# A change to a kernel

A Trainium2 kernel in raw Bass. Each change is traced through the code before it is run; then its result is given, and at the end why.

## The inputs

From the reference program:

~~~python
D_MODEL = 1024
BATCH = 1
SEQ = 256
DEPTH = 1
GRID_W = 64
CTX_LEN = 256
N_BRANCH = 3
BRANCH_WIDTH = D_MODEL // 2
POOL_WINDOWS = (2, 4, 8, 16)
POOL_GROUPS = len(POOL_WINDOWS)
POOL_GROUP_DIM = BRANCH_WIDTH // POOL_GROUPS
DIFF_HEAD_DIM = 64
DIFF_HEADS = BRANCH_WIDTH // (2 * DIFF_HEAD_DIM)
DIFF_V_DIM = 2 * DIFF_HEAD_DIM
DIFF_QK_WIDTH = DIFF_HEADS * 2 * DIFF_HEAD_DIM
DIFF_V_WIDTH = DIFF_HEADS * DIFF_V_DIM
ROPE_AXIS_FREQS = DIFF_HEAD_DIM // 4
ROPE_THETA = 10000.0
Q_BLOCK = 128
RWKV_HEAD = 64
RWKV_HEADS = BRANCH_WIDTH // RWKV_HEAD
RWKV_WIDTH = RWKV_HEADS * RWKV_HEAD
DECAY_LORA = 64
AAA_LORA = 64
GATE_LORA = 128
RWKV_SPLITS = (RWKV_WIDTH, RWKV_WIDTH, RWKV_WIDTH, 2 * DECAY_LORA, 2 * AAA_LORA, GATE_LORA)
RWKV_IN = 3 * RWKV_WIDTH + 2 * DECAY_LORA + 2 * AAA_LORA + GATE_LORA
IN_SPLITS = (BRANCH_WIDTH, DIFF_QK_WIDTH, DIFF_QK_WIDTH, DIFF_V_WIDTH, RWKV_IN, N_BRANCH * D_MODEL)
N_GROUPS = 4
EXPERTS_PER_GROUP = 8
TOP_K = 2
N_MOD = 6
def setup_inputs(seed=0):
    out = dict(first_inputs(seed))
    for name, value in second_inputs(seed + 1).items():
        if name != "x":
            out[name + "_2"] = value
    return out
def setup_inputs(seed=0):
    import zlib
    import numpy as np
    out = dict(_drawn_inputs(seed))
    spreads = {}
    factors = {'norm1_g': 2.801,
     'pool_scale': 2.903,
     'q_norm_g': 6.383,
     'k_norm_g': 5.819,
     'lambda_qk': 8.0,
     'subln_g': 4.424,
     'decay_w2': 4.473,
     'aaa_a2': 3.102,
     'k_k': 3.183,
     'gn_w': 6.814,
     'gn_b': 7.977,
     'mla_q_norm_2': 8.0,
     'mla_kv_norm_2': 8.0,
     'na_rel_bias_2': 28.394,
     'swa_sinks_2': 56.404}
    for name, (base, spread) in spreads.items():
        noise = np.random.default_rng([zlib.crc32(name.encode()), seed]).standard_normal(out[name].shape)
        drawn = base * np.exp(spread * noise) if base else spread * noise
        out[name] = jnp.asarray(drawn.astype(out[name].dtype))
    for name, factor in factors.items():
        out[name] = (out[name] * factor).astype(out[name].dtype)
    return out
~~~

## The kernel

This version passes the check below. Parts that the changes do not touch are left out, as marked.

~~~python
import math
from contextlib import ExitStack
import numpy as np
import concourse.bass as bass
from concourse import mybir
F32 = mybir.dt.float32
U32 = mybir.dt.uint32
I32 = mybir.dt.int32
ALU = mybir.AluOpType
ACT = mybir.ActivationFunctionType
AX = mybir.AxisListType.X
P = 128
D = 1024
KD = D // P
SEQ = 256
CTX = 256
# ... lines 17 to 36 left out
UPT = TILE // P
# ... lines 38 to 72 left out
        before = a < b if d == 0 else a > b
        upto = a <= b if d == 0 else a >= b
        after = a > b if d == 0 else a < b
# ... lines 76 to 101 left out
PARAM_WIDTHS = [
    ("c1", 16), ("c2", 16), ("b_ada", 96), ("mod_b0", 96), ("mod_b1", 96), ("norm1_g", 8), ("norm2_g", 8),
# ... lines 104 to 111 left out
N_ADA = 48 * KD
# ... lines 113 to 121 left out
ADA = N_ADA // UPT
N_TILES = PRE + POST
for _n in (N_ADA, N_QKVP, N_RW, N_MERGE, N_OUT, N_EVEN, N_FFN, N_ODD):
    assert _n % UPT == 0
# ... lines 126 to 130 left out
        self.full, self.back, self.chain = full, back, chain
# ... lines 132 to 151 left out
    def does(self, ins):
        ins.then_inc(self.chain, 1)
        self.n_chain += 1
        self.eng.wait_ge(self.chain, self.at("chain_" + self.name, self.n_chain))
    def signals(self, ins, name):
        sem = self.named(name)
        ins.then_inc(sem, 1)
        self.own[name] = self.own.get(name, 0) + 1
        self.eng.wait_ge(sem, self.at(name, self.own[name]))
def build(nc, dram, out):
    with ExitStack() as ctx:
# ... lines 163 to 165 left out
        def S(name):
            if name not in sems:
                sems[name] = ctx.enter_context(nc.semaphore(name))
            return sems[name]
# ... lines 170 to 176 left out
        mod2a = sb("mod2a", 96)
        mod2b = sb("mod2b", 96)
# ... lines 179 to 192 left out
        banks = [ctx.enter_context(nc.psum_tensor(f"bank{i}", [P, 512], F32)) for i in range(8)]
        H = Ht[:, :].rearrange("p (k t) -> p k t", k=KD)
        A = At[:, :].rearrange("p (k t) -> p k t", k=KD)
# ... lines 196 to 198 left out
        def Q(name, i=0, n=1):
            o, w = PARAM_AT[name]
            return par[:, o + i:o + i + n]
# ... lines 202 to 211 left out
        back = {n: S(f"{n}_gave_back") for n in ("act", "dve")}
# ... lines 213 to 227 left out
        cond2 = A[:, 4, 0:CTX].rearrange("p (k n) -> p k n", k=KD)
# ... lines 229 to 253 left out
        for d, spans in enumerate((((15360, 2048), (19456, 1280)), ((20736, 2048), (22784, 2560)))):
            o, o2 = spans[0][0], spans[1][0]
            SC[d] = dict(
# ... lines 257 to 312 left out
        qk_sq = region(ATT + 3072, 1024, "p (x t) -> p x t", x=2)
        rs2 = region(ATT, 1024, "p (x t) -> p x t", x=2)
        pads = [region(ATT + 1024 + 288 * x, 288) for x in range(4)]
        dstd = region(ATT + 5120, 1024, "p (h t) -> p h t", h=4)
        RKs = region(19456, 1024, "p (j t) -> p j t", j=4)
        bon = region(10240, 256)
        rtmp = region(ATT2, 256)
        cnt_c, swa_c = region(16640, 1024), region(5120, 512)
        def ktvt(d):
# ... lines 322 to 327 stand in the diff
                        nm=small[:, MX + 8 * (u % 4):MX + 8 * (u % 4) + 2],
                        den=small[:, MX + 8 * (u % 4) + 2:MX + 8 * (u % 4) + 4],
                        inv=small[:, MX + 8 * (u % 4) + 4:MX + 8 * (u % 4) + 6],
                        aux=small[:, MX + 8 * (u % 4) + 6:MX + 8 * (u % 4) + 8])
        def pair(u, base, qk, nk, pv, to, bias=None, sink=None, comb=False, need=()):
            return dict(work(u, base), qk=qk, nk=nk, pv=pv, out=to, bias=bias, sink=sink, comb=comb, need=need)
        HALF = (slice(0, 64), slice(64, 128))
        def diff_pairs():
            out = []
            for h in range(4):
                for qt in range(2):
                    qs = slice(qt * P, (qt + 1) * P)
                    out.append(pair(len(out), ATT, [(q_in[r, h, qs], k_in[r, h, :]) for r in HALF], T,
                                    [lambda x, h=h: v_in[:, x, h * P:(h + 1) * P]], w1a[:, h, qs], comb=True))
            return out
# ... lines 343 to 383 left out
        def _(pe):
            st = {"n": 0, "rr": 0, "unit": 0, "loop": None, "banks": 8, "full": full, "back": back, "ring": ring_full, "free": tile_free}
            gave = {"act": 0, "dve": 0}
# ... lines 387 to 400 left out
            def done(j, last):
# ... lines 402 to 404 left out
                gave[reader] += 1
                last_user[b] = (reader, gave[reader])
                reads[reader].append((banks[b], st["n"]))
            def drained(*who):
                for w in who or ("act", "dve"):
                    if gave[w]:
                        pe.wait_ge(st["back"][w], at("back_" + w, gave[w]))
            def unit(n=1):
                u = st["unit"]
                t, o = divmod(u, UPT)
                assert o + n <= UPT
# ... lines 416 to 430 left out
            def modulation_out():
                pe.wait_ge(back["act"], st["rows"])
                j = job("dve")
                for c in range(4):
                    last = nc.tensor.transpose(banks[j[0]][:, c * P:(c + 1) * P], rs_t[:, c * P:(c + 1) * P], ident)
                done(j, last)
            def modulation(x, of, cond, flush=True):
                if x and x % KD == 0 and flush:
                    modulation_out()
                if x == of:
                    return
                k = x % KD
                if k == 0:
                    st["mod"] = job("act", own=True)
                b = banks[st["mod"][0]]
                ws = unit(UPT)
                for g in range(4):
                    last = mm(b[32 * g:32 * g + 32, :], cond[:, k, :], ws[:, g * 512:(g + 1) * 512],
                              k == 0, k == KD - 1)
                if k < KD - 1:
                    last.then_inc(full, 1)
                    st["n"] += 1
                else:
                    done(st["mod"], last)
                    st["rows"] = gave["act"]
            def transposes_in(src, cols, name):
                marks[name] = dict(gave)
# ... lines 458 to 464 left out
            def norm(name, sq, cols):
                marks[name] = dict(gave)
# ... lines 467 to 481 left out
                marks["spread_" + name] = gave["dve"]
# ... lines 483 to 487 left out
                        if normed and m == 0:
                            pe.wait_ge(S("normed_" + normed), k + 1)
                        last = mm(banks[j[0]][:, 0:n], unit(), A[:, k, cols], k == 0, k == KD - 1)
                    done(j, last)
            def project_tok(reader, src=A):
                w = [unit(4) for _ in range(KD)]
                st["free"][-2] = st["free"][-1] = st["n"] + 4
                for i in range(4):
                    j = job(reader)
# ... lines 497 to 503 stand in the diff
                for u in range(n + 3):
                    if u < n:
                        it = pairs[u]
                        for sem, count in it["need"]:
                            pe.wait_ge(S(sem), count)
                        js = [job("act"), job("act")]
                        last = [None, None]
                        for c in range(0, it["nk"], SEQ):
                            for x in range(2):
                                l, r = it["qk"][x]
                                biased = it["bias"] is not None and c == CTX
                                last[x] = mm(banks[js[x][0]][:, c:c + SEQ], l, r[:, c:c + SEQ], True, not biased)
                        if it["bias"] is not None:
                            for x in range(2):
                                o, far = it["bias"][x]
                                last[x] = mm(banks[js[x][0]][:, o:o + far.shape[1]], ident, far, False, True)
                        for x in range(2):
                            done(js[x], last[x])
                        scored[name].append(([reads["act"][-2], reads["act"][-1]], gave["act"]))
                    if 0 <= u - 2 < n:
                        it = pairs[u - 2]
                        for x in range(len(it["pv"])):
                            pe.wait_ge(S("prob_" + name), len(it["pv"]) * (u - 2) + x + 1)
                            j = job("act")
                            for c in range(it["nk"] // P):
                                last = nc.tensor.transpose(banks[j[0]][:, c * P:(c + 1) * P],
                                                           it["p"][x][:, c * P:(c + 1) * P], ident)
                            done(j, last)
                        turned[u - 2] = gave["act"]
                    if 0 <= u - 3 < n:
                        it = pairs[u - 3]
                        pe.wait_ge(back["act"], turned[u - 3])
                        j = job("dve")
                        nk = it["nk"] // P
                        rows = HALF if len(it["pv"]) == 2 else (slice(0, P),)
                        for c in range(nk):
                            for x in range(len(it["pv"])):
# ... lines 541 to 546 stand in the diff
                    j = job("dve")
                    for k in range(KD):
                        last = mm(banks[j[0]][:, 0:n], unit(), src(k), k == 0, k == KD - 1)
                    done(j, last)
            def ffn(n, name, normed):
                marks[name] = dict(gave)
                for f in range(FT):
                    for reader in ("act", "dve"):
                        j = job(reader)
                        for k in range(KD):
# ... lines 557 to 561 left out
                marks["res_" + name] = dict(gave)
# ... lines 563 to 571 left out
            pe.wait_ge(S("silu_c"), 1)
            st["banks"] = 7
            for x in range(KD):
                modulation(x, ADA, cond1)
            modulation_out()
            st["banks"] = 8
            pe.wait_ge(S("tables_in"), 16)
            marks["proj1"] = dict(gave)
# ... lines 580 to 591 left out
            marks["qk_rooted"], marks["keys_rooted"] = rooted, keys_rooted
# ... lines 593 to 599 left out
            for x in range(8):
# ... lines 601 to 605 left out
                rooted.append(gave["act"])
                for y in (KD + 2 * x, KD + 2 * x + 1):
                    modulation(y, ADA, cond1, flush=y > KD)
# ... lines 609 to 611 left out
                j = job("dve")
                last = mm(banks[j[0]][:, 0:SEQ], C("perm64"), src, True, True)
                done(j, last)
                if x >= 4:
                    jt = x - 4
                    pe.wait_ge(S("kk_sq"), jt + 1)
                    j = job("act")
                    last = mm(banks[j[0]][:, :], blk, e1 if jt % 2 == 0 else e2, True, True)
                    done(j, last)
# ... lines 621 to 635 stand in the diff
            marks["lora"] = dict(gave)
            for x in range(8):
                d, jt = divmod(x, 4)
                for wname, src in (("w2", u_w), ("a2", u_a)):
                    j = job("act")
                    last = mm(banks[j[0]][:, :], sw1[wname][64 * d:64 * d + 64, jt * P:(jt + 1) * P],
                              src[64 * d:64 * d + 64, :], True, True)
                    done(j, last)
            for jt in range(4):
# ... lines 645 to 662 stand in the diff
                two = 128 if lat else 64
                def ar(d, jt, c):
                    x = 4 * d + jt
                    return ARL[:, x, c - 4, :] if lat else ARC[:, x, c, :]
                tk = lambda c: slice(c * CH, (c + 1) * CH)
                ready = {}
                marks["step", step] = dict(gave)
                for d in range(2):
                    c = cs[d]
# ... lines 672 to 689 left out
                    ready[d] = dict(gave)
                for level in range(5):
                    for d in range(2):
# ... lines 693 to 695 left out
                        if level > 0:
# ... lines 697 to 700 left out
                            done(j, last)
                        if level < 4:
                            j = job("act")
                            b = banks[j[0]][:, :].rearrange("p (j n) -> p j n", j=4)
                            for jt in range(4):
                                mk = w["BM"][:, jt, 0:64] if level == 0 else w["MA"][:, jt, 0:64]
                                ak = w["Ad"][:, jt, :] if level == 0 else w["MA"][:, jt, 64:128]
                                if level < 3:
                                    quad(b[:, jt, 0:64], ak, mk)
# ... lines 710 to 717 stand in the diff
                    j = job("act")
                    b = banks[j[0]][:, :].rearrange("p (j n) -> p j n", j=4)
                    for jt in range(4):
                        quad(b[:, jt, 0:64], w["Ao"][:, jt, :], w["Pt"][:, jt, :])
                        last = quad(b[:, jt, 64:128], w["Pt"][:, jt, :], id2)
                    done(j, last)
                    ready[d] = dict(gave)
                for d in range(2):
                    w = SC[d]
                    pe.wait_ge(back["act"], ready[d]["act"])
                    j = job("dve")
                    b = banks[j[0]][:, 0:256].rearrange("p (j n) -> p j n", j=4)
                    for jt in range(4):
# ... lines 731 to 737 stand in the diff
                    if step:
                        pe.wait_ge(S("state_ready"), 2 * (step - 1) + d + 1)
                    j = job("act")
                    b = banks[j[0]][:, 0:256].rearrange("p (j n) -> p j n", j=4)
                    for jt in range(4):
                        for hh in range(2):
                            h = slice(64 * hh, 64 * hh + 64)
                            if step:
                                mm(b[h, jt, :], ar(d, jt, c)[h, 0:64], w["state"][h, jt, :], True, False)
                            last = mm(b[h, jt, :], w["KM"][h, jt, 0:64], w["vt"][h, jt, :], not step, True)
                    done(j, last)
                    ready_x[d] = gave["act"]
                for d in range(2):
# ... lines 751 to 758 left out
                    ready_u[d] = gave["act"]
                for d in range(2):
# ... lines 761 to 769 left out
                                mm(b[h, jt, :], w["BM"][h, jt, 64:128], w["Uu"][h, jt, :], False, False)
                                last = mm(b[h, jt, :], w["KM"][h, jt, 64:128], w["vt"][h, jt, :], False, True)
                        done(j, last)
                    if step < NCH - 1:
                        j = job("dve")
                        b = banks[j[0]][:, 0:256].rearrange("p (j n) -> p j n", j=4)
                        for jt in range(4):
                            for hh in range(2):
                                h = slice(64 * hh, 64 * hh + 64)
# ... lines 779 to 786 stand in the diff
                b = banks[j[0]][:, :].rearrange("p (j c n) -> p j c n", j=2, c=4)
                for j2 in range(2):
                    for c in range(4):
                        last = quad(b[:, j2, c, :], ysum[:, c, 2 * half + j2, :], id2)
                done(j, last)
            for jt in range(4):
                j = job("dve")
                last = mm(banks[j[0]][:, 0:SEQ], blk, rk_t[:, jt, :], True, True)
                done(j, last)
            phase(3)
            marks["merge"] = dict(gave)
# ... lines 798 to 874 left out
            marks["gathered"] = dict(gave)
            drained()
            n_rounds = rounds(pe)
            outer = (dict(st), dict(gave))
            st.update(n=PER["n"], unit=0, rr=0, full=full_x, back=back_x, ring=ring_x, free=free_x)
            gave.update(act=PER["act"], dve=PER["dve"])
            for x, who in enumerate(ORDER):
                last_user[x % 8] = (who, ORDER[:x + 1].count(who))
            with nc.tensor.Fori(0, n_rounds) as it:
# ... lines 884 to 897 left out
                marks["expert"] = dict(gave)
                drained("act")
                two_experts("act", hte, 2)
                pe.wait_ge(st["back"]["dve"], at("back_dve", marks["expert"]["dve"]))
                scatter(0)
                two_experts("dve", hte, 2)
                product = gave["dve"]
# ... lines 905 to 910 left out
                turned = gave["act"]
# ... lines 912 to 921 left out
            assert st["n"] == 2 * PER["n"] and len(free_x) == BODY
            assert all(gave[w] == 2 * PER[w] for w in gave)
            st.update(outer[0])
            gave.update(outer[1])
# ... lines 926 to 942 left out
            marks["proj2"] = dict(gave)
# ... lines 944 to 948 left out
            marks["mla"] = dict(gave)
# ... lines 950 to 968 left out
            up = dict(gave)
# ... lines 970 to 984 left out
            attention("even", even_pairs())
# ... lines 986 to 990 left out
            marks["proj3"] = dict(gave)
# ... lines 992 to 1009 left out
            attention("swa", swa_pairs())
# ... lines 1011 to 1023 left out
            assert st["unit"] == N_TILES * UPT, (st["unit"] / UPT, N_TILES)
        @block.scalar
        def _(act):
# ... lines 1027 to 1034 left out
            def norm(name, sq, cols, after=None, lead=0):
                n = cols.stop - cols.start
                for k in range(KD):
                    if after:
                        act.wait_ge(back["dve"], marks[after]["dve"] + k + 1)
# ... lines 1040 to 1042 left out
            def modulate(name, cols, shift):
                for k in range(KD):
                    if name != "n1" and k < KD - 1:
                        act.wait_ge(S("scaled_" + name), k + 1)
                    elif name != "n1":
                        act.wait_ge(back["dve"], marks["spread_" + name])
                    for x in ((0, 1) if cols.start == 0 else (0,)):
                        seg = LAT if x == 0 else slice(0, CTX)
                        sc = coef[:, 2 * k + x:2 * k + x + 1] if shift is not None else Q("final_norm", k)
                        bias = shift[:, 2 * k + x:2 * k + x + 1] if shift is not None else 0.0
                        ins = f(A[:, k, seg], A[:, k, seg], ACT.Identity, bias=bias, scale=sc)
                        if x == 1 or cols.start != 0:
                            a.signals(ins, "normed_" + name)
            def copies(n, dst, scale=1.0):
                for x in range(n):
                    b = a.take()
                    o = dst(x)
                    a.given(f(o, view(b, o), ACT.Copy, scale=scale))
            def view(b, o):
                n = o.free_size()
                v = b[:, 0:n]
# ... lines 1064 to 1070 stand in the diff
                        it = pairs[u]
                        for x in range(2):
                            act.wait_ge(S("max_" + name), 2 * u + x + 1)
                            if x == 0 and it["sink"] is not None:
                                f(it["aux"], it["aux"], ACT.Exp)
                            b = a.take()
                            a.given(f(it["p"][x][:, 0:it["nk"]], b[:, 0:it["nk"]], ACT.Exp, bias=it["nm"][:, x:x + 1],
                                      accum_out=it["den"][:, x:x + 1]))
                    if 0 <= u - 2 < n:
                        it = pairs[u - 2]
# ... lines 1081 to 1089 stand in the diff
                    a.given(f(rs_t[:, :], b[:, :], ACT.Copy))
            copies(KD, lambda k: H[:, k, :])
            act.wait_ge(back["act"], a.n_back)
            norm("n1", sq_t, slice(0, T))
            act.dma_start(sw[:, 0:SW1_W], dram["sw1"]).then_inc(S("small_in"), 16)
            act.dma_start(region(16640, 1280), dram["cnt"]).then_inc(S("counts_in"), 16)
            act.wait_ge(back["dve"], marks["spread_n1"])
            modulation(KD - 1)
            act.wait_ge(S("coef_n1"), 1)
            modulate("n1", slice(0, T), mod1[:, 0:16])
# ... lines 1100 to 1105 left out
            for x in range(8):
# ... lines 1107 to 1110 left out
                act.wait_ge(back["act"], a.n_back)
                a.signals(f(qk_sq[:, x % 2, 0:n], src, ACT.Square), "qk_sq")
                b = a.take()
                a.gives(f(rs2[:, x % 2, 0:n], b[:, 0:n], ACT.Sqrt, bias=eps_c[:, 2:3] if x < 4 else eps_c[:, 0:1],
                          scale=1.0 if x < 4 else 1.0 / 64))
                modulation(KD + 2 * x + 1)
                if x >= 4:
                    jt = x - 4
                    if jt >= 2:
# ... lines 1120 to 1127 stand in the diff
                a.gives(f(dstd[:, h, :], b[:, 0:SEQ], ACT.Sqrt,
                          bias=eps_c[:, 0:1], scale=1.0 / P))
            barrier(a, "", 1)
# ... lines 1131 to 1138 stand in the diff
                    a.given(f(dst[:, x, :], b[:, :], ACT.Sigmoid, bias=Q(bias, x)))
            for jt in range(4):
                b = a.take()
                a.given(f(g_out[:, jt, :], b[:, 0:SEQ], ACT.Copy))
            for x in range(8):
                act.wait_ge(S("cumulated"), x + 1)
                f(dch[:, x, :], tots[:, x, :], ACT.Exp, scale=LOG_DECAY)
                f(e1, cumt, ACT.Exp, scale=LOG_DECAY)
                f(e2, e4, ACT.Exp, scale=LOG_DECAY)
                a.signals(f(e3, cumt, ACT.Exp, scale=-LOG_DECAY), "exps")
# ... lines 1149 to 1155 stand in the diff
                    a.given(f(ktvt(d), b[:, :], ACT.Copy))
                for level in range(4):
                    for d in range(2):
# ... lines 1159 to 1170 stand in the diff
                        a.given(f(SC[d][key], b, ACT.Copy))
            act.wait_ge(S("y_var"), 1)
            a.signals(f(small[:, GNC:GNC + 16], small[:, GNC:GNC + 16], ACT.Sqrt, bias=eps_c[:, 1:2], scale=1.0 / 64),
                      "y_std")
            barrier(a, "", 3)
            for i in range(3 * KD):
                if i >= 6:
                    act.wait_ge(S("branch_mixed"), i - 5)
                b = a.take()
# ... lines 1180 to 1200 left out
            with nc.scalar.Fori(0, n_rounds) as it:
                a.it, a.step = it, {"full": PER["n"], "back_act": PER["act"], "back_dve": PER["dve"]}
                b = a.take()
                a.given(f(sgl, b[:, :], ACT.Silu))
# ... lines 1205 to 1221 left out
            modulate("n3", slice(0, T), mod2a[:, 0:16])
# ... lines 1223 to 1244 left out
            attention("even", even_pairs())
            barrier(a, "", 9)
            norm("n4", sq_b, slice(0, T), after="res_n4")
            modulate("n4", slice(0, T), mod2a[:, 48:64])
            def ffn(n, name):
                for g in range(FT):
                    if g >= 2:
                        act.wait_ge(back["dve"], marks[name]["dve"] + g - 1)
                    b = a.take()
                    a.given(f(sgf[:, g % 2, 0:n], b[:, 0:n], ACT.Silu))
# ... lines 1255 to 1257 left out
            modulate("n5", slice(0, T), mod2b[:, 0:16])
# ... lines 1259 to 1262 left out
            attention("swa", swa_pairs())
            norm("n6", sq_b, LAT, after="res_n6")
            modulate("n6", LAT, mod2b[:, 48:64])
# ... lines 1266 to 1276 left out
        def _(dve):
# ... lines 1278 to 1288 left out
            def modulation(x, m, bias):
                if x and x % KD == 0:
                    g = slice(32 * (x // KD - 1), 32 * (x // KD))
                    b = v.take()[:, :].rearrange("p (c g r) -> p c g r", c=4, g=4)[:, :, :, 0:2]
                    mv_, bv = (z[:, g].rearrange("p (g c x) -> p c g x", c=4, g=4) for z in (m, bias))
                    v.given(tt(mv_, b, bv, ADD))
            def norm(name, cols, m, part, g=None):
# ... lines 1296 to 1305 left out
                dve.wait_ge(back["act"], marks[name]["act"] + 1)
# ... lines 1307 to 1309 left out
                if late:
                    for k in range(KD):
                        ins = tt(A[:, k, cols], H[:, k, cols], spread[:, 0:n], MUL)
                    v.gives(ins)
                    modulation(KD, mod1, Q("b_ada", 0, 96))
                    dve.wait_ge(back["dve"], v.n_back)
                    coefficients()
                    v.signals(V.memset(small[:, LM + 5:LM + 6], 0.0), "coef_n1")
                    return
                for k in range(KD):
                    ins = tt(A[:, k, cols], H[:, k, cols], spread[:, 0:n], MUL)
                    if k < KD - 1:
# ... lines 1322 to 1334 stand in the diff
                        for x, (b, count) in enumerate(scored[name][u][0]):
                            dve.wait_ge(full, count)
                            ins = V.tensor_reduce(nm[:, x:x + 1], b[:, 0:nk], AX, MAX, negate=True)
                            if it["sink"] is None:
                                ins.then_inc(S("max_" + name), 1)
                        if it["sink"] is not None:
                            of = lambda z: z.rearrange("p (g j) -> p j g", g=2)[:, it["sink"], :]
                            v.does(ins)
                            v.does(tt(nm, nm, of(negsink), ALU.min))
                            tt(it["aux"], nm, of(negsink), SUB).then_inc(S("max_" + name), 2)
                    if 0 <= u - 1 < n:
                        it = pairs[u - 1]
                        nk, p, inv = it["nk"], it["p"], it["inv"]
                        dve.wait_ge(back["act"], scored[name][u - 1][1])
                        if it["sink"] is not None:
                            v.does(tt(it["den"], it["den"], it["aux"], ADD))
                        v.does(V.reciprocal(inv, it["den"]))
                        if it["comb"]:
                            v.does(tt(inv[:, 1:2], inv[:, 1:2], neglam, MUL))
                            v.does(ts(p[1], p[1], inv[:, 1:2], None, MUL))
                            stt(out=p[0], in0=p[0], scalar=inv[:, 0:1], in1=p[1], op0=MUL, op1=ADD)\
                                .then_inc(S("prob_" + name), 1)
                        else:
                            for x in range(2):
                                ts(p[x][:, 0:nk], p[x][:, 0:nk], inv[:, x:x + 1], None, MUL)\
                                    .then_inc(S("prob_" + name), 1)
                dve.wait_ge(back["dve"], v.n_back)
# ... lines 1362 to 1369 left out
            norm("n1", slice(0, T), mod1, 1, Q("norm1_g", 0, 8))
# ... lines 1371 to 1374 left out
            for g, w in enumerate(POOL_WINDOWS):
                dve.wait_ge(back["act"], marks["proj1"]["act"] + g + 1)
# ... lines 1377 to 1391 left out
            for g in range(4):
                b = v.take()
                v.given(ts(pool_out[:, g, :], b[:, 0:SEQ], Q("pool_scale", g), None, MUL))
# ... lines 1395 to 1402 left out
            v.does(tt(c0t, Q("mu0", 0, 15), Q("mu1", 0, 15), ADD))
            v.does(ts(c0t, c0t, -1.0, 1.0, MUL, ADD))
            def keys_squared(jt):
                e = e1 if jt % 2 == 0 else e2
                v.does(ts(KK[:, jt, :], u_k[:, jt, :], Q("k_k", jt), None, MUL))
                v.signals(tt(e, KK[:, jt, :], KK[:, jt, :], MUL), "kk_sq")
            def unit_keys(jt):
                dve.wait_ge(back["act"], marks["keys_rooted"][jt])
# ... lines 1411 to 1414 left out
            def shift(m):
# ... lines 1416 to 1426 left out
                v.does(stt(out=ds[:, :, 1:SEQ], in0=ss[:, :, 0:SEQ - 1], scalar=Q("mu0", m), in1=ds[:, :, 1:SEQ],
                           op0=MUL, op1=ADD))
                v.gives(stt(out=ds[:, :, 0:SEQ - 1], in0=ss[:, :, 1:SEQ], scalar=Q("mu1", m),
                            in1=ds[:, :, 0:SEQ - 1], op0=MUL, op1=ADD))
            for x in range(8):
# ... lines 1432 to 1435 left out
                dve.wait_ge(back["act"], marks["qk_rooted"][x])
                v.does(V.reciprocal(r, r))
                v.signals(stt(out=src, in0=src, scalar=Q("q_norm_g" if x < 4 else "k_norm_g"), in1=r,
                              op0=MUL, op1=MUL), "qk_normed")
                if x == 4:
                    modulation(2 * KD, mod1, Q("b_ada", 0, 96))
                if x >= 4:
                    keys_squared(x - 4)
                shift(2 * x)
                rotate(lat, C("cos64"), C("sin64"), pads[2][:, 0:SEQ], "rotated")
                if x >= 5:
                    unit_keys(x - 5)
                if 2 * x + 1 < NRW:
# ... lines 1449 to 1464 stand in the diff
                r = RKs[:, jt, :]
                v.does(tt(r, AG[:, jt, LAT], AG[:, 4 + jt, LAT], ADD))
                v.does(ts(r, r, Q("k_a", jt), oneka[:, jt:jt + 1], MUL, ADD))
                v.does(ts(r, r, oneka[:, jt:jt + 1], None, ADD))
                v.does(tt(r, r, u_k[:, jt, LAT], MUL))
                v.does(stt(out=r, in0=r, scalar=Q("r_k", jt), in1=u_r[:, jt, :], op0=MUL, op1=MUL))
            for x in range(8):
                d, jt = divmod(x, 4)
                lw, ag = LW[:, x, :], AG[:, x, :]
# ... lines 1474 to 1482 left out
                v.does(ts(lw, ag, Q("k_a", jt), oneka[:, jt:jt + 1], MUL, ADD))
                v.does(tt(lw, lw, u_k[:, jt, :], MUL))
                v.does(tt(ag, ag, KK[:, jt, :], MUL))
                dve.wait_ge(S("exps"), x + 1)
                kk = KK[:, jt, :].rearrange("p (c n) -> p c n", c=NCH)
                ee = e2.rearrange("p (c n) -> p c n", c=NCH)
                stt(out=ARC[:, x, :, :], in0=ee[:, 0:4, :], scalar=-1.0, in1=kk[:, 0:4, :], op0=MUL, op1=MUL)
                stt(out=ARL[:, x, :, 0:64], in0=ee[:, 4:8, :], scalar=-1.0, in1=kk[:, 4:8, :], op0=MUL, op1=MUL)
                tt(ARL[:, x, :, 64:128], e1[:, LAT].rearrange("p (c n) -> p c n", c=4),
                   u_r[:, jt, :].rearrange("p (c n) -> p c n", c=4), MUL)
# ... lines 1493 to 1509 stand in the diff
                two = 128 if lat else 64
                bc = lambda mk: mk.unsqueeze(1).broadcast_to((P, 4, mk.shape[1]))
                j4 = lambda b, n=512: b[:, 0:n].rearrange("p (j n) -> p j n", j=4)
                for d in range(2):
                    w = SC[d]
                    b = v.take()
                    v.gives(tt(w["BM"][:, :, 0:two], j4(b)[:, :, 0:two], bc(C(f"mB{d}")[:, 0:two]), MUL))
                    tt(w["Pt"], w["BM"][:, :, 0:64], bc(C("eye64")), ADD)
                    b = v.take()
                    v.given(tt(w["KM"][:, :, 0:two], j4(b)[:, :, 0:two], bc(C(f"mK{d}")[:, 0:two]), MUL))
                    b = v.take()
                    tt(w["Ad"], j4(b, 256), bc(C(f"mA{d}")[:, 0:64]), MUL)
                    tt(w["Ao"], j4(b, 256), bc(C(f"mA{d}")[:, 64:128]), MUL)
                    v.given(V.tensor_copy(w["bt"], b[:, 256:512].rearrange("p (j n) -> p j n", j=4)))
                dve.wait_ge(back["dve"], v.n_back)
                for level in range(1, 6):
# ... lines 1526 to 1533 stand in the diff
                        b = v.take()
                        y = ysum[:, c - 4, :, :]
                        if step < 6:
                            v.gives(V.tensor_copy(y, j4(b, 256)))
                        else:
                            v.gives(tt(y, y, j4(b, 256), ADD))
                    if step < NCH - 1:
                        b = v.take()
                        dd = dch[:, 4 * d:4 * d + 4, c].unsqueeze(2).broadcast_to((P, 4, 64))
                        if step:
                            v.gives(tt(w["state"], w["state"], j4(b, 256), ADD))
                            v.signals(tt(w["state"], w["state"], dd, MUL), "state_ready")
# ... lines 1546 to 1552 stand in the diff
            v.does(V.tensor_reduce(mean, y16, AX, ADD))
            v.does(ts(mean, mean, 1.0 / 64, None, MUL))
            v.does(tt(y16, y16, b16(mean), SUB))
            v.does(tt(ysq, y16, y16, MUL))
            v.signals(V.tensor_reduce(var, ysq, AX, ADD), "y_var")
            dve.wait_ge(S("y_std"), 1)
            v.does(V.reciprocal(var, var))
            v.signals(tt(y16, y16, b16(var), MUL), "y_normed")
            for half in range(2):
                b = v.take()[:, :].rearrange("p (j t) -> p j t", j=2)
                for x in range(2):
                    jt = 2 * half + x
                    ins = ts(rwo[:, jt, :], b[:, x, :], Q("gn_w", jt), Q("gn_b", jt), MUL, ADD)
# ... lines 1566 to 1572 left out
            for m in range(KD):
                for n in range(3):
                    i = 3 * m + n
                    b = v.take()
                    dve.wait_ge(back["act"], marks["merge"]["act"] + i + 1)
# ... lines 1578 to 1600 left out
            norm("n2", LAT, mod1, 4, Q("norm2_g", 0, 8))
# ... lines 1602 to 1689 left out
            dve.wait_ge(back["act"], marks["gathered"]["act"])
# ... lines 1691 to 1698 left out
            with nc.vector.Fori(0, n_rounds) as it:
# ... lines 1700 to 1704 left out
                dve.wait_ge(back_x["act"], v.at("back_act", marks["expert"]["act"] + 1))
# ... lines 1706 to 1727 left out
            norm("n3", slice(0, T), mod2a, 1)
# ... lines 1729 to 1733 left out
            dve.wait_ge(back["act"], marks["mla"]["act"] + 1)
            v.does(V.reciprocal(rq[:, :], rq[:, :]))
            for x in range(2):
                v.signals(stt(out=pq[:, x, :], in0=pq[:, x, :], scalar=Q("mla_q_norm", x), in1=rq[:, :],
                              op0=MUL, op1=MUL), "mla_normed")
            dve.wait_ge(back["act"], marks["mla"]["act"] + 2)
            v.does(V.reciprocal(rk, rk))
            v.signals(stt(out=ckv, in0=ckv, scalar=Q("mla_kv_norm"), in1=rk, op0=MUL, op1=MUL), "mla_normed")
# ... lines 1742 to 1752 left out
            attention("even", even_pairs())
            barrier(v, "", 9)
            residual(mod2a, 2, slice(0, T))
            norm("n4", slice(0, T), mod2a, 4)
            def ffn(n, name, m):
                for g in range(FT):
                    b = v.take()
                    dve.wait_ge(back["act"], marks[name]["act"] + g + 1)
                    v.given(tt(hid[:, g, 0:n], sgf[:, g % 2, 0:n], b[:, 0:n], MUL))
                residual(m, 5, slice(T - n, T))
            ffn(T, "f0", mod2a)
            norm("n5", slice(0, T), mod2b, 1)
            dve.wait_ge(back["act"], marks["proj3"]["act"] + 10)
            for x in range(9):
                rotate(okk[:, LAT] if x == 8 else oq[:, x, :], C("cos64"), C("sin64"), rtmp)
            v.does(ts(negsink, Q("sinks", 0, 16), -1.0, None, MUL))
            barrier(v, "", 10)
            attention("swa", swa_pairs())
            residual(mod2b, 2, LAT)
            norm("n6", LAT, mod2b, 4)
            ffn(SEQ, "f1", mod2b)
# ... lines 1774 to 1801 left out
def pack(inputs):
# ... lines 1803 to 1820 left out
    ada = slabs(g["w_ada"][0]).reshape(ADA, UPT, P, P)
# ... lines 1822 to 1843 left out
    assert stream.shape[0] == n * UPT
# ... lines 1845 to 1848 left out
    par = {
        "c1": two(g["c"], g["c_ctx"]), "c2": two(g["c_2"], g["c_ctx_2"]), "b_ada": two(g["b_ada"], g["b_ada"]),
        "mod_b0": two(g["mod_b_2"][0], g["mod_b_2"][0]), "mod_b1": two(g["mod_b_2"][1], g["mod_b_2"][1]),
# ... lines 1852 to 1894 left out
~~~

## The check

Each version is built for the chip and then run in the instruction-level simulator with its race detector on. The run must end, and the outputs must be finite and agree with the reference within bounds. A version can fail by a data race, a semaphore race, a deadlock, NaN or inf, wrong values, a read of memory that it has not written, or a refusal by the build. The simulator fills memory that was never written with NaN and refuses most reads of bytes that still belong to an earlier tile.

## Change 1, to the kernel above

~~~diff
--- before.py
+++ after.py
@@ -322,6 +322,11 @@
             o = 19456 if d == 0 else 22784
             return region(o + 256, 512)
         marks = {}
+        with_diff, with_norm = (1, 2, 1, 1, 1, 1, 1, 1, 1, 2, 2), (3, 3, 2, 2)
+        assert sum(with_diff) + sum(with_norm) == ADA
+        def tiles_of(i):
+            steps = with_diff + with_norm
+            return range(sum(steps[:i]), sum(steps[:i + 1]))
         def work(u, base):
             at = lambda o: [region(base + o + 512 * i, 512) for i in range(2)]
             return dict(p=at(1024 * (u % 3)), t=at(3072 + 1024 * (u % 2)),
@@ -497,7 +502,7 @@
                     for k in range(KD):
                         last = mm(banks[j[0]][:, :], src[:, k, i * P:(i + 1) * P], w[k], k == 0, k == KD - 1)
                     done(j, last)
-            def attention(name, pairs):
+            def attention(name, pairs, between=lambda u: None):
                 n = len(pairs)
                 turned = {}
                 scored[name] = []
@@ -541,6 +546,7 @@
                                 last = mm(banks[j[0]][rows[x], 0:P], it["pv"][x](c), it["t"][x][:, c * P:(c + 1) * P],
                                           c == 0, c == nk - 1)
                         done(j, last)
+                    between(u)
             def out_proj(src, n, name):
                 marks[name] = dict(gave)
                 for m in range(KD):
@@ -621,15 +627,22 @@
                     keys_rooted.append(gave["act"])
                 rwkv_tile(2 * x + 1)
             modulation_out()
-            st["banks"] = 8
             pe.wait_ge(S("rotated"), 8)
-            attention("diff", diff_pairs())
-            marks["diffnorm"] = dict(gave)
+            def second_slab(i):
+                if i == 0:
+                    pe.wait_ge(S("silu_c2"), 1)
+                for y in tiles_of(i):
+                    modulation(y, ADA, cond2)
+            attention("diff", diff_pairs(), second_slab)
+            marks["diffnorm"] = {}
             for h in range(4):
+                second_slab(len(with_diff) + h)
+                marks["diffnorm"][h] = dict(gave)
                 pe.wait_ge(S("diff_sq"), h + 1)
                 j = job("act")
                 last = mm(banks[j[0]][:, 0:SEQ], ones, w1b[:, h, :], True, True)
                 done(j, last)
+            modulation_out()
             phase(1)
             drained("dve")
             pe.wait_ge(S("lora_in"), 2)
@@ -645,18 +658,15 @@
                 j = job("act")
                 last = mm(banks[j[0]][:, 0:SEQ], sw1["g2"][:, jt * P:(jt + 1) * P], u_g, True, True)
                 done(j, last)
-            st["banks"] = 7
-            pe.wait_ge(S("silu_c"), 2)
-            for x in range(ADA):
-                modulation(x, 2 * ADA, cond2)
+            for x in range(ADA + 1):
+                modulation(x, ADA, cond2)
             phase(2)
+            st["banks"] = 8
             def quad(o, l, r, start=True, stop=True):
                 for hh in range(2):
                     h = slice(64 * hh, 64 * hh + 64)
                     last = mm(o[h], l[h], r[h], start, stop)
                 return last
-            later = iter(range(ADA, 2 * ADA + 1))
-            modulate_later = lambda: modulation(next(later), 2 * ADA, cond2)
             for step in range(NCH):
                 lat = step >= NCH // 2
                 cs = [step, (3 - step) if not lat else (NCH - 1 - (step - 4))]
@@ -710,8 +720,6 @@
                                 last = quad(b[:, jt, 64:128], mk, ak)
                             done(j, last)
                         ready[d] = dict(gave)
-                    if level % 2:
-                        modulate_later()
                 for d in range(2):
                     w = SC[d]
                     pe.wait_ge(back["dve"], ready[d]["dve"])
@@ -731,7 +739,6 @@
                         last = quad(b[:, jt, :], w["MA"][:, jt, 64:128], w["MA"][:, jt, 0:64])
                     done(j, last)
                     ready[d] = dict(gave)
-                modulate_later()
                 ready_x, ready_u = {}, {}
                 for d in range(2):
                     w, c = SC[d], cs[d]
@@ -779,8 +786,6 @@
                                 mm(b[h, jt, :], w["bt"][h, jt, :], w["Uu"][h, jt, :], True, False)
                                 last = mm(b[h, jt, :], w["kt"][h, jt, :], w["vt"][h, jt, :], False, True)
                         done(j, last)
-            modulate_later()
-            st["banks"] = 8
             pe.wait_ge(S("y_normed"), 1)
             for half in range(2):
                 j = job("dve")
@@ -1064,7 +1069,7 @@
                 if len(o.shape) == 3:
                     v = v.rearrange("p (a b) -> p a b", b=o.shape[2])
                 return v
-            def attention(name, pairs):
+            def attention(name, pairs, between=lambda u: None):
                 n = len(pairs)
                 for u in range(n + 2):
                     if u < n:
@@ -1081,9 +1086,11 @@
                         for x in range(len(it["pv"])):
                             b = a.take()
                             a.given(f(it["t"][x][:, 0:it["nk"]], b[:, 0:it["nk"]], ACT.Copy))
+                    between(u)
             act.wait_ge(S("eps_set"), 1)
             c_of = lambda n: Q(n, 0, 16).rearrange("p (k x) -> p k x", x=2)
             a.signals(f(cond1[:, :, 0:2], c_of("c1"), ACT.Silu), "silu_c")
+            f(Q("c2", 0, 16), Q("c2", 0, 16), ACT.Silu).then_inc(S("second_silu"), 1)
             def modulation(x):
                 if x % KD == KD - 1:
                     b = a.take()
@@ -1120,8 +1127,13 @@
                         act.wait_ge(S("kk_unit"), jt - 1)
                     b = a.take()
                     a.given(f(e3 if jt % 2 == 0 else e4, b[:, :], ACT.Sqrt))
-            attention("diff", diff_pairs())
+            def second_slab(i):
+                for y in tiles_of(i):
+                    modulation(y)
+            attention("diff", diff_pairs(), second_slab)
+            second_slab(len(with_diff) - 1)
             for h in range(4):
+                second_slab(len(with_diff) + h)
                 act.wait_ge(S("diff_evac"), 1)
                 a.signals(f(w1b[:, h, :], w1a[:, h, :], ACT.Square), "diff_sq")
                 b = a.take()
@@ -1131,8 +1143,6 @@
             act.wait_ge(S("shifted"), 1)
             a.signals(f(u_w, u_w, ACT.Tanh), "lora_in")
             a.signals(f(u_g, u_g, ACT.Sigmoid), "lora_in")
-            act.wait_ge(S("cond_cleared"), 1)
-            a.signals(f(cond2[:, :, 0:2], c_of("c2"), ACT.Silu), "silu_c")
             for x in range(8):
                 for dst, bias in ((LW, "w0"), (AG, "a0")):
                     b = a.take()
@@ -1149,7 +1159,6 @@
                 if x in (2, 5, 7):
                     modulation(KD - 1)
             barrier(a, "", 2)
-            later = iter(range(ADA, 2 * ADA))
             for step in range(NCH):
                 for d in range(2):
                     b = a.take()
@@ -1159,12 +1168,9 @@
                         b = a.take()[:, :].rearrange("p (j n) -> p j n", j=4)
                         lo = 0 if level < 3 else 64
                         a.given(f(SC[d]["MA"][:, :, lo:128], b[:, :, lo:128], ACT.Copy))
-                    if level % 2:
-                        modulation(next(later))
                 for d in range(2):
                     b = a.take()[:, :].rearrange("p (j n) -> p j n", j=4)
                     a.given(f(SC[d]["MA"], b, ACT.Copy))
-                modulation(next(later))
                 for key in ("X", "Uu"):
                     for d in range(2):
                         b = a.take()[:, 0:256].rearrange("p (j n) -> p j n", j=4)
@@ -1322,13 +1328,14 @@
                         ins.then_inc(S("scaled_" + name), 1)
                     else:
                         v.given(ins)
-            def attention(name, pairs):
+            def attention(name, pairs, between=lambda u: None):
                 n = len(pairs)
                 for u in range(n + 4):
                     if 0 <= u - 4 < n:
                         it = pairs[u - 4]
                         b = v.take()
                         v.given(V.tensor_copy(it["out"], b[:, 0:P]))
+                    between(u - 1)
                     if u < n:
                         it = pairs[u]
                         nk, nm = it["nk"], it["nm"]
@@ -1449,16 +1456,22 @@
                     shift(2 * x + 1)
             modulation(ADA, mod1, Q("b_ada", 0, 96))
             unit_keys(3)
-            attention("diff", diff_pairs())
+            v.does(V.memset(cond2, 0.0))
+            dve.wait_ge(S("second_silu"), 1)
+            v.signals(V.tensor_copy(cond2[:, :, 0:2], Q("c2", 0, 16).rearrange("p (k x) -> p k x", x=2)), "silu_c2")
+            def second_slab(i):
+                for y in tiles_of(i) if i >= 0 else ():
+                    modulation(y, mod2a, Q("mod_b0", 0, 96))
+            attention("diff", diff_pairs(), second_slab)
             v.signals(V.memset(small[:, LM + 5:LM + 6], 0.0), "diff_evac")
             for h in range(4):
-                dve.wait_ge(back["act"], marks["diffnorm"]["act"] + h + 1)
+                second_slab(len(with_diff) + h)
+                dve.wait_ge(back["act"], marks["diffnorm"][h]["act"] + 1)
                 v.does(V.reciprocal(dstd[:, h, :], dstd[:, h, :]))
                 v.does(ts(dstd[:, h, :], dstd[:, h, :], Q("subln_g"), 1 - LAM_INIT, MUL, MUL))
                 v.does(tt(att_out[:, h, :], w1a[:, h, :], dstd[:, h, :], MUL))
             barrier(v, "", 1)
             v.signals(V.memset(small[:, LM + 5:LM + 6], 0.0), "shifted")
-            v.signals(V.memset(cond2, 0.0), "cond_cleared")
             v.does(ts(oneka, Q("k_a", 0, 4), -1.0, 1.0, MUL, ADD))
             dve.wait_ge(back["act"], marks["lora"]["act"] + 16)
             for jt in range(4):
@@ -1493,17 +1506,11 @@
                 tt(ag, ag, e3, MUL)
                 v.does(tt(lw, lw, e3, MUL))
                 if x in (3, 6):
-                    modulation(KD * (x // 3), mod2a, Q("mod_b0", 0, 96))
+                    modulation(KD * (x // 3), mod2b, Q("mod_b1", 0, 96))
+            modulation(ADA, mod2b, Q("mod_b1", 0, 96))
             for jt in range(4):
                 v.does(V.tensor_copy(rk_t[:, jt, :], RKs[:, jt, :]))
             barrier(v, "", 2)
-            later = iter(range(ADA, 2 * ADA + 1))
-            def modulate_later():
-                x = next(later)
-                if x <= ADA:
-                    modulation(x, mod2a, Q("mod_b0", 0, 96))
-                else:
-                    modulation(x - ADA, mod2b, Q("mod_b1", 0, 96))
             for step in range(NCH):
                 lat = step >= NCH // 2
                 cs = [step, (3 - step) if not lat else (NCH - 1 - (step - 4))]
@@ -1526,8 +1533,6 @@
                     for d in range(2):
                         b = v.take()
                         v.gives(tt(SC[d]["Pt"], SC[d]["Pt"], j4(b, 256), ADD))
-                    if level % 2:
-                        modulate_later()
                 for d in range(2):
                     w, c = SC[d], cs[d]
                     if lat:
@@ -1546,7 +1551,6 @@
                         else:
                             v.gives(V.tensor_copy(w["state"], j4(b, 256)))
                             v.signals(tt(w["state"], w["state"], dd, MUL), "state_ready")
-            modulate_later()
             y16 = sw[:, 0:1024].rearrange("p (x n) -> p x n", x=16)
             mean, var = small[:, GNC + 16:GNC + 32], small[:, GNC:GNC + 16]
             b16 = lambda z: z.unsqueeze(2).broadcast_to((P, 16, 64))
~~~

### Trace

1. Hunks in order.
 - Tables `with_diff`, `with_norm` and `tiles_of`: indices only.
 - PE `attention` gains `between(u)` at the end of each trip.
 - PE main: banks stay at 7, `second_slab` reads `cond2` after `silu_c2`, `marks["diffnorm"]` becomes per head, and one `modulation_out()` follows the norm loop.
 - PE after the lora: `modulation` for x in 0..ADA, with banks back to 8 after `phase(2)`.
 - PE scan: four removals of `modulate_later` or of its iterator.
 - ACT: `between(u)`, an early Silu in place on `c2` with `second_silu`, `second_slab` calls, and removal of the `cond_cleared` wait and the late `silu_c`.
 - ACT scan: calls removed.
 - DVE `attention`: `between(u - 1)` after the product copy.
 - DVE main: memset and copy to `cond2`, `silu_c2`, `second_slab` on `mod2a`, a new diffnorm wait, and `cond_cleared` removed.
 - DVE after the lora: three `modulation` calls now target `mod2b`. The scan calls are removed.

2. Table sizes. `N_ADA = 48 * KD` = 384. A slab tile holds `UPT` units, and `ws[:, g * 512:...]` with four groups needs 2048 columns, so UPT is 16 and ADA is 24. `with_diff` sums to 14 and `with_norm` to 10, total 24, so the assert holds. Tiles by i: 0:{0}, 1:{1,2}, 2:{3}, 3:{4}, 4:{5}, 5:{6}, 6:{7}, 7:{8}, 8:{9}, 9:{10,11}, 10:{12,13}, 11:{14,15,16}, 12:{17,18,19}, 13:{20,21}, 14:{22,23}. No entry contains 24.

3. Is `cond2` written before its first PE read? ACT runs Silu on `c2` and increments `second_silu`. DVE clears `cond2` with `v.does`, which waits on its own chain, then waits for `second_silu` at 1, copies, and signals `silu_c2`. PE waits `silu_c2` at 1 when i == 0. Two writers of `cond2` on one engine are separated by the chain wait. The old `silu_c` count of 2 and `cond_cleared` lose both their waiters and their increments, so neither is orphaned.

4. `cond2` is `A[:, 4, 0:CTX]`, and the projections read A on PE. The memset comes after `modulation(ADA, mod1, ...)`, whose take needs the transposes that PE issues after the last `rwkv_tile`. TensorE matmuls complete in program order according to the Trainium skill (TensorE: Matmul & The Clock Gate), so those reads are over. Whether another diff-phase buffer aliases this slice lies in left-out lines.

5. Does attention with seven rotating banks block itself? Middle trip, jobs in order: S_u, S_u, T_(u-2), V_(u-3), then S_(u+1), S_(u+1), T_(u-1), V_(u-2). Distance 7 makes V_(u-2) reuse the first S_u bank, which ACT gives back at its trip u. T_(u-1) reuses V_(u-4), which DVE copies at its trip u before the probabilities of u-1, and T_(u-1) waits for those anyway. S_(u+1) reuses S_(u-1) and T_(u-3) banks. None needs later PE work, so no cycle arises.

6. Take order on ACT. PE trips are 0..10, each ending with slab(u). ACT trips are 0..9 with slab(u), then an explicit `second_slab(len(with_diff) - 1)`, that is 10. PE trip 10 has only V_7 for DVE before slab 10, so the ACT sequence agrees. A take happens at y = 7 (trip 6), y = 15 (slab 11) and y = 23 (slab 14), each before that head's norm take, as on PE. Three ACT rows jobs meet three ACT takes.

7. The flush at y = 8 in PE trip 7 waits for `st["rows"]`. ACT makes that copy in its trip 6, before exp 7, which itself waits for DVE's max 7. No wait points forward. The norm wait `marks["diffnorm"][h]["act"] + 1` is recorded after the slab and before the norm job, so it counts the right Sqrt.

8. Take order on DVE during attention. DVE trip u takes V_(u-4), then slab(u-1), and PE trip u-1 issued V_(u-4), then slab(u-1). At u = 0 the index is -1 and gives an empty tuple; at u = 11 it gives slab 10. The y = 8 flush is met in DVE trip 8, and the y = 16 flush in `second_slab(11)`, after `diff_evac`. Both agree.

9. How many `job("dve")` flushes does the second slab make, and how many takes answer them? On PE, `modulation` flushes at x = 8 and x = 16 only, since x never reaches 24. The added `modulation_out()` after the norm loop makes a third: `j = job("dve")`, transposes, `done(j, last)`, with `gave["dve"]` increased. On DVE, `modulation(x, m, bias)` takes only if `x and x % KD == 0`. `second_slab(14)` runs 22 and 23, neither a multiple of 8. The next lines are the `att_out` product, `barrier(v, "", 1)`, `shifted`, `oneka`, then `dve.wait_ge(back["act"], marks["lora"]["act"] + 16)`. There is no `modulation(ADA, mod2a, Q("mod_b0", 0, 96))` among them. The removed `modulate_later` held that call in its `x <= ADA` arm. For the second slab PE makes three jobs and DVE takes two.

10. Could the later calls absorb it? After the lora DVE calls modulation with 8, 16 and ADA, all into `mod2b`. PE's third slab flushes at 8, 16 and 24, three more. Totals for both slabs are six jobs against five takes, and those five lie on the wrong side of the lora wait for this job.

11. What waits on the missing give? After `modulation_out()` and `phase(1)` PE runs `drained("dve")`, which is `pe.wait_ge(st["back"][w], at("back_" + w, gave[w]))` with gave including the third flush. Call that value G. DVE has given G-1 when it passes its barrier. To give again it must pass the wait for `marks["lora"]["act"] + 16`. Those ACT gives answer lora matmuls that PE issues only after `drained("dve")`. ACT can Tanh and Sigmoid `u_w` and `u_g`, then stops in its take for the first lora job. PE waits for DVE, DVE waits for ACT, ACT waits for PE. The cycle has no timing in it.

12. Remaining places. Third slab: ACT takes after x = 2, 5, 7, and DVE's x = 3, 6 and final calls would follow them in order. Removing all scan calls is matched on PE, ACT and DVE. Had execution continued, `mod2a[:, 64:96]` would have received no modulation and every later DVE take would read the preceding job's bank, but that point is never reached. The barrier body and the take helper are left out; the printed drain count already decides.

13. Weighing. The `cond2` handover, seven-bank rotation and attention interleave hold on the printed lines. The final flush of the second slab has a producer and no consumer before a full drain, on every schedule. The forecast is a hang at PE's `drained("dve")` after phase 1, before any wrong value can be output.

Verdict before the run: it deadlocks (chance of passing: 3 in 100).

### Result

The version deadlocked.

~~~text
DeadlockException: Deadlock detected!
simulate(): machine quiescent with 29 timeline(s) still parked — deadlock:
  core 0 I-11561: parked on SemWait { wait: SyncWait { sync_type: semaphore, id: 103, ant_name: Some("act_gave_back"), wait_mode: sem_ge_imm, wait_value: Some(87), wait_reg: None }, receive_overhead_ns: 7 }
  core 0 I-14081: parked on SemWait { wait: SyncWait { sync_type: semaphore, id: 100, ant_name: Some("product_complete"), wait_mode: sem_ge_imm, wait_value: Some(176), wait_reg: None }, receive_overhead_ns: 0 }
  core 0 I-14514: parked on SemWait { wait: SyncWait { sync_type: semaphore, id: 96, ant_name: Some("barrier_Pool_Activation_PE_DVE_SP_gather"), wait_mode: sem_ge_imm, wait_value: Some(4), wait_reg: None }, receive_overhead_ns: 8 }
[cut]
~~~

## Trying a fix

Steps 9 to 11 found this: the second slab's third flush has no DVE take. The `act_gave_back` 87 park fits DVE's lora wait; PE's park is cut. The `mod2a` ADA call must stand before `barrier(v, "", 1)`.

~~~diff
--- before.py
+++ after.py
@@ -1471,4 +1471,5 @@
                 v.does(ts(dstd[:, h, :], dstd[:, h, :], Q("subln_g"), 1 - LAM_INIT, MUL, MUL))
                 v.does(tt(att_out[:, h, :], w1a[:, h, :], dstd[:, h, :], MUL))
+            modulation(ADA, mod2a, Q("mod_b0", 0, 96))
             barrier(v, "", 1)
             v.signals(V.memset(small[:, LM + 5:LM + 6], 0.0), "shifted")
~~~

The added take answers the flush issued after the four norm jobs, so `drained("dve")` can pass, and `mod2a[:, 64:96]` is filled. The second slab then has three DVE jobs and three takes, as has the third slab. No later printed take needs moving. The remaining risk is a race or wrong values from left-out aliases of `cond2` or `rs_t` in the attention phase, which the deadlock could have hidden. Chance of passing: 82 in 100.

The patched version passed the check.

The run confirms the missing take and the patched order; the patched version was not run on a chip. The patch cures the fault and gives up nothing. "must stand before `barrier(v, "", 1)`" is too strong: on the printed lines the call has to precede DVE's lora wait, so just after the barrier is another place, if the left-out barrier body allows it. The reading of the `act_gave_back` park as the lora wait is not certain, since it rests on left-out counts.

## Why change 1 failed

The deciding rule comes from the code: every counted job needs its take and give before the full drain. Before the change, the second slab's last flush was issued and answered at the first `modulate_later()` call inside the scan, on DVE through the `x <= ADA` arm. A chip would hang too, since the Trainium skill (Debugging Trainium Hangs) lists unsatisfiable semaphore waits as a cause.

The trace in hindsight. The forecast was right, and steps 9 to 11 decided it. Step 10 is wrong in one clause: of the five takes only the three into `mod2b` lie after the lora wait. The two into `mod2a` lie before it, but they answer the flushes at 8 and 16, so the third flush still has no take.

Step 2 inferred `UPT` as 16 from the slice widths. Step 4 left open whether `cond2` aliases a live buffer. Step 12 left the bodies of the barrier and of take unseen. The pass of the patched version shows no fault the check can see in the `cond2` handover, the seven-bank rotation or the early Silu; it settles nothing about them on a chip.

To carry over. When a software-pipelined producer or its readers are moved, count jobs against takes per reader up to the next full drain, and check that the final flush still has its taker.
